# A change to a kernel

A Trainium2 kernel in Tile for eight cores. Each change is traced through the code before it is run; then its result is given, and at the end why.

## The reference

~~~python
import math
import jax, jax.numpy as jnp
from jax import lax
import numpy as np
D_MODEL = 1024
BATCH = 1
SEQ = 256
DEPTH = 2
MLA_HEADS = 8
MLA_NOPE = 64
MLA_ROPE = 32
MLA_QK = MLA_NOPE + MLA_ROPE
MLA_V = 64
Q_LORA = 384
KV_LORA = 256
ROPE_THETA = 10000.0
Q_BLOCK = 128
MLA_WIDTH = MLA_HEADS * MLA_V
HG_HEADS = 4
HG_DK = 128
HG_DV = 128
HG_CHUNK = 32
HG_KW = HG_HEADS * HG_DK
HG_WIDTH = HG_HEADS * HG_DV
D_FF = -(-8 * D_MODEL // (3 * 256)) * 256
NORM_EPS = 1e-6
IN_SPLITS = (Q_LORA, KV_LORA, MLA_ROPE, HG_KW, HG_KW, HG_WIDTH, HG_WIDTH, D_MODEL, D_MODEL)
D_IN = sum(IN_SPLITS)
kernel_name = "hybrid_mla_hgrn2_gated_merge"
def rms_norm(x, g):
    xf = x.astype(jnp.float32)
    y = xf * lax.rsqrt(jnp.mean(xf * xf, axis=-1, keepdims=True) + NORM_EPS)
    return (y * g.astype(jnp.float32)).astype(x.dtype)
def rope_tables(seq):
    pos = jnp.arange(seq, dtype=jnp.float32)
    inv_freq = 1.0 / (ROPE_THETA ** (jnp.arange(0, MLA_ROPE, 2, dtype=jnp.float32) / MLA_ROPE))
    ang = pos[:, None] * inv_freq[None, :]
    return jnp.cos(ang), jnp.sin(ang)
def apply_rope(x, cos, sin):
    half = x.shape[-1] // 2
    xf = x.astype(jnp.float32)
    x1, x2 = xf[..., :half], xf[..., half:]
    return jnp.concatenate([x1 * cos - x2 * sin, x1 * sin + x2 * cos], axis=-1).astype(x.dtype)
def mla_mixer(c_q, c_kv, k_pe, norm_cq, w_uq, norm_ckv, w_ukv, q_norm, k_norm, cos, sin):
    B, T, _ = c_q.shape
    q = (rms_norm(c_q, norm_cq) @ w_uq).reshape(B, T, MLA_HEADS, MLA_QK)
    kv = (rms_norm(c_kv, norm_ckv) @ w_ukv).reshape(B, T, MLA_HEADS, MLA_NOPE + MLA_V)
    k_nope, v = kv[..., :MLA_NOPE], kv[..., MLA_NOPE:]
    k = jnp.concatenate([k_nope, jnp.broadcast_to(k_pe[:, :, None, :], (B, T, MLA_HEADS, MLA_ROPE))], axis=-1)
    q = rms_norm(q, q_norm)
    k = rms_norm(k, k_norm)
    c, s = cos[:, None, :], sin[:, None, :]
    q = jnp.concatenate([q[..., :MLA_NOPE], apply_rope(q[..., MLA_NOPE:], c, s)], axis=-1)
    k = jnp.concatenate([k[..., :MLA_NOPE], apply_rope(k[..., MLA_NOPE:], c, s)], axis=-1)
    scale = MLA_QK ** -0.5
    outs = []
    for blk in range(T // Q_BLOCK):
        s0 = blk * Q_BLOCK
        s1 = s0 + Q_BLOCK
        qb, kb, vb = q[:, s0:s1], k[:, :s1], v[:, :s1]
        logits = jnp.einsum('bqhd,bkhd->bhqk', qb, kb).astype(jnp.float32) * scale
        mask = (s0 + jnp.arange(Q_BLOCK))[:, None] >= jnp.arange(s1)[None, :]
        logits = jnp.where(mask, logits, -jnp.inf)
        p = jax.nn.softmax(logits, axis=-1).astype(v.dtype)
        outs.append(jnp.einsum('bhqk,bkhd->bqhd', p, vb))
    return jnp.concatenate(outs, axis=1).reshape(B, T, MLA_WIDTH)
def hgrn2_mixer(q, f_logit, i, g, lb, out_norm):
    B, T, _ = q.shape
    N, C = T // HG_CHUNK, HG_CHUNK
    lbf = lb.astype(jnp.float32)
    log_f = jnp.logaddexp(jnp.log(lbf), jnp.log1p(-lbf) + jax.nn.log_sigmoid(f_logit.astype(jnp.float32)))
    k = -jnp.expm1(log_f)
    def to_chunks(a, d):
        return a.astype(jnp.float32).reshape(B, N, C, HG_HEADS, d).transpose(1, 0, 3, 2, 4)
    qc = to_chunks(q, HG_DK)
    kc = to_chunks(k, HG_DK)
    vc = to_chunks(i, HG_DV)
    bc = jnp.cumsum(to_chunks(log_f, HG_DK), axis=3)
    causal = jnp.arange(C)[:, None] >= jnp.arange(C)[None, :]
    def step(S, inp):
        qx, kx, vx, bx = inp
        b_last = bx[:, :, -1:, :]
        o_inter = jnp.einsum('bhck,bhkv->bhcv', qx * jnp.exp(bx), S)
        diff = bx[:, :, :, None, :] - bx[:, :, None, :, :]
        decay = jnp.exp(jnp.where(causal[:, :, None], diff, -jnp.inf))
        A = jnp.einsum('bhtk,bhsk,bhtsk->bhts', qx, kx, decay)
        o_intra = jnp.einsum('bhts,bhsv->bhtv', A, vx)
        S_new = jnp.exp(b_last[:, :, 0, :])[..., None] * S + jnp.einsum('bhsk,bhsv->bhkv', kx * jnp.exp(b_last - bx), vx)
        return S_new, o_inter + o_intra
    S0 = jnp.zeros((B, HG_HEADS, HG_DK, HG_DV), jnp.float32)
    _, o = lax.scan(step, S0, (qc, kc, vc, bc))
    o = o.transpose(1, 0, 3, 2, 4).reshape(B, T, HG_HEADS, HG_DV).astype(q.dtype)
    o = rms_norm(o, out_norm) * jax.nn.silu(g.reshape(B, T, HG_HEADS, HG_DV))
    return o.reshape(B, T, HG_WIDTH)
def setup_float32(seed: int = 0) -> dict:
    key = jax.random.key(0)
    ks = jax.random.split(key, 20)
    def w(k, shape, fan_in):
        return jax.random.normal(k, shape, jnp.float32) * fan_in ** -0.5
    def gain(k, shape):
        return 1.0 + 0.02 * jax.random.normal(k, shape, jnp.float32)
    L = DEPTH
    return {
        "x": jax.random.normal(ks[0], (BATCH, SEQ, D_MODEL), jnp.float32),
        "norm_mix": gain(ks[1], (L, D_MODEL)),
        "w_in": w(ks[2], (L, D_MODEL, D_IN), D_MODEL),
        "mla_norm_cq": gain(ks[3], (L, Q_LORA)),
        "mla_w_uq": w(ks[4], (L, Q_LORA, MLA_HEADS * MLA_QK), Q_LORA),
        "mla_norm_ckv": gain(ks[5], (L, KV_LORA)),
        "mla_w_ukv": w(ks[6], (L, KV_LORA, MLA_HEADS * (MLA_NOPE + MLA_V)), KV_LORA),
        "mla_q_norm": gain(ks[7], (L, MLA_QK)),
        "mla_k_norm": gain(ks[8], (L, MLA_QK)),
        "hg_lb_logits": 0.5 * jax.random.normal(ks[9], (L, HG_KW), jnp.float32),
        "hg_out_norm": gain(ks[10], (L, HG_DV)),
        "w_proj_a": w(ks[11], (L, MLA_WIDTH, D_MODEL), MLA_WIDTH),
        "w_proj_b": w(ks[12], (L, HG_WIDTH, D_MODEL), HG_WIDTH),
        "w_out": w(ks[13], (L, D_MODEL, D_MODEL), D_MODEL),
        "norm_ffn": gain(ks[14], (L, D_MODEL)),
        "w_gate": w(ks[15], (L, D_MODEL, D_FF), D_MODEL),
        "w_up": w(ks[16], (L, D_MODEL, D_FF), D_MODEL),
        "w_down": w(ks[17], (L, D_FF, D_MODEL), D_FF),
    }
def reference_float32(x, norm_mix, w_in, mla_norm_cq, mla_w_uq, mla_norm_ckv, mla_w_ukv, mla_q_norm, mla_k_norm,
              hg_lb_logits, hg_out_norm, w_proj_a, w_proj_b, w_out, norm_ffn, w_gate, w_up, w_down):
    T = x.shape[1]
    cos, sin = rope_tables(T)
    p = jax.nn.softmax(hg_lb_logits.astype(jnp.float32), axis=0)
    lower_bounds = jnp.maximum(jnp.cumsum(p, axis=0) - p[0:1], 0.0)
    offsets = [int(o) for o in np.cumsum(IN_SPLITS)[:-1]]
    for l in range(DEPTH):
        h = rms_norm(x, norm_mix[l])
        z = h @ w_in[l]
        c_q, c_kv, k_pe, hq, hf, hi, hg, g_a, g_b = jnp.split(z, offsets, axis=-1)
        y_a = mla_mixer(c_q, c_kv, k_pe, mla_norm_cq[l], mla_w_uq[l], mla_norm_ckv[l], mla_w_ukv[l],
                        mla_q_norm[l], mla_k_norm[l], cos, sin) @ w_proj_a[l]
        y_b = hgrn2_mixer(hq, hf, hi, hg, lower_bounds[l], hg_out_norm[l]) @ w_proj_b[l]
        y = jax.nn.sigmoid(g_a) * y_a + jax.nn.sigmoid(g_b) * y_b
        x = x + y @ w_out[l]
        h = rms_norm(x, norm_ffn[l])
        x = x + (jax.nn.silu(h @ w_gate[l]) * (h @ w_up[l])) @ w_down[l]
    return x
_drawn_inputs = setup_float32
def setup_float32(seed=0):
    import zlib
    import numpy as np
    out = dict(_drawn_inputs(seed))
    spreads = {}
    factors = {'mla_norm_cq': 8.0,
     'mla_norm_ckv': 8.0,
     'mla_q_norm': 8.0,
     'mla_k_norm': 8.0,
     'hg_out_norm': 5.457}
    for name, (base, spread) in spreads.items():
        noise = np.random.default_rng([zlib.crc32(name.encode()), seed]).standard_normal(out[name].shape)
        drawn = base * np.exp(spread * noise) if base else spread * noise
        out[name] = __import__('jax').numpy.asarray(drawn.astype(out[name].dtype))
    for name, factor in factors.items():
        out[name] = (out[name] * factor).astype(out[name].dtype)
    return out
def setup_inputs():
    return {k: jnp.asarray(v).astype(jnp.bfloat16) for k, v in setup_float32(0).items()}
def reference(**inputs):
    out = reference_float32(**{k: v.astype(jnp.float32) for k, v in inputs.items()})
    return jax.tree.map(lambda v: v.astype(jnp.bfloat16), out)
~~~

## The kernel

This version passes the check below. Parts that the changes do not touch are left out, as marked.

~~~python
import numpy as np
import ml_dtypes
import concourse.bass as bass
from concourse import mybir
FP32 = mybir.dt.float32
BF16 = mybir.dt.bfloat16
FP16 = mybir.dt.float16
AF = mybir.ActivationFunctionType
OP = mybir.AluOpType
AX = mybir.AxisListType
ALL8 = ("core_a", "core_b", "hbm")
GROUPS = [list(range(8))]
T = 256
EPS = 1e-6
O_CKV, O_KPE, O_HQ, O_HF, O_HI, O_HG, O_GA, O_GB = 384, 640, 672, 1184, 1696, 2208, 2720, 3744
FF_CHUNKS = [(0, 128), (128, 128), (256, 96)]
# ... lines 17 to 32 left out
def _tables():
    p = np.arange(128)
    ident = np.eye(128, dtype=np.float32)
    cneg = np.where(p[None, :] > p[:, None], -1e30, 0.0).astype(np.float32)
    hgm = np.zeros((128, 6, 64), np.float32)
    for l in range(6):
        h = 1 << l
        for c in range(64):
            b = c // h
            hgm[b * 2 * h:b * 2 * h + h, l, c] = 1.0
    pos = np.arange(T, dtype=np.float32)
    inv = (1.0 / (np.float32(10000.0) ** (np.arange(0, 32, 2, dtype=np.float32) / np.float32(32)))).astype(np.float32)
# ... lines 45 to 61 stand in the diff
    from contextlib import ExitStack
    with ExitStack() as es:
        sb = es.enter_context(tc.sbuf_pool(name="sb", bufs=1))
        ps = es.enter_context(tc.psum_pool(name="ps", bufs=1))
        _Kernel(tc, nc, ins, outs[0], sb, ps).run()
class _Plan:
# ... lines 68 to 73 stand in the diff
        i = len(self.tasks)
        deps = {}
        def dep(j, soft):
            deps[j] = deps.get(j, True) and soft
# ... lines 78 to 88 stand in the diff
            self.wr[k] = i
            self.rd[k] = []
        deps.pop(i, None)
        self.tasks.append([eng, dur, fn, list(deps), fill])
        return i
    def run(self):
        n = len(self.tasks)
        succ = [[] for _ in range(n)]
        for i, t in enumerate(self.tasks):
            for j in t[3]:
                succ[j].append(i)
        lp = [0.0] * n
        for i in range(n - 1, -1, -1):
            eng, dur = self.tasks[i][:2]
# ... lines 103 to 110 left out
        order = []
        while any(queue.values()):
            best = None
            for eng, q in queue.items():
# ... lines 115 to 117 left out
                t0 = min(max(ready[i], f) for i in q)
                c = [i for i in q if max(ready[i], f) <= t0]
                i = min(c, key=lambda j: j) if eng in ("W", "SP") else max(c, key=lambda j: (lp[j], -j))
                if best is None or (t0, i) < best[:2]:
                    best = (t0, i, eng)
            t0, i, eng = best
            queue[eng].remove(i)
            dur = self.tasks[i][1]
            free[eng] = t0 + dur
            order.append((t0, i))
            for j in succ[i]:
                ready[j] = max(ready[j], t0 + dur + self.lat(i, j))
                left[j] -= 1
                if not left[j]:
                    queue.setdefault(self.tasks[j][0], []).append(j)
# ... lines 133 to 160 stand in the diff
def _dv(n, k=1):
    return 69 + 1.04 * n + 57 * (k - 1)
def _av(n, sb=0):
    return 51 + 0.833 * n + 43 * sb
class _Kernel:
    def __init__(self, tc, nc, ins, out, sb, ps):
        self.tc, self.nc, self.ins, self.out, self.sb, self.psp = tc, nc, ins, out, sb, ps
        self.plan = _Plan()
        self.tiles = {}
        self.bank = [ps.tile([128, 512], FP32, name=f"bank{i}") for i in range(8)]
        self.W = [dict(), dict()]
        self.anchor = None
        self.anchors = {}
        self.plan_arrivals = []
    def T(self, name, shape, dt=FP32):
        if name not in self.tiles:
            self.tiles[name] = self.sb.tile(shape, dt, name=name)
        return self.tiles[name]
    def pe(self, dur, fn, r, w, fill=None):
        return self.plan.add("PE", dur, fn, r, w, fill)
    def filler(self, out):
        m, n = out.shape[0], out.shape[1]
        self.nc.tensor.matmul(out, lhsT=self.ones16[:, 0:m], rhs=self.ones16[:, 0:n], start=True, stop=True)
    def dv(self, dur, fn, r, w):
        return self.plan.add("DVE", dur, fn, r, w)
    def ac(self, dur, fn, r, w):
        return self.plan.add("ACT", dur, fn, r, w)
    def po(self, dur, fn, r, w):
        return self.plan.add("POOL", dur, fn, r, w)
    def tt(self, out, a, b, op=OP.mult):
        return self.nc.vector.tensor_tensor(out=out, in0=a, in1=b, op=op)
    def ts(self, out, a, s1, op0=OP.mult, s2=None, op1=None):
        if s2 is None:
            return self.nc.vector.tensor_scalar(out=out, in0=a, scalar1=s1, scalar2=None, op0=op0)
        return self.nc.vector.tensor_scalar(out=out, in0=a, scalar1=s1, scalar2=s2, op0=op0, op1=op1)
    def stt(self, out, a, s, b, op0=OP.mult, op1=OP.mult):
        return self.nc.vector.scalar_tensor_tensor(out=out, in0=a, scalar=s, in1=b, op0=op0, op1=op1)
    def act(self, out, in_, func, **kw):
        return self.nc.scalar.activation(out, in_, func, **kw)
    def mm(self, out, lhsT, rhs, start=True, stop=True, **kw):
        return self.nc.tensor.matmul(out, lhsT=lhsT, rhs=rhs, start=start, stop=stop, **kw)
    def rsqrt(self, out, in_):
        shp = list(in_.shape)
        n = int(np.prod(shp[1:]))
        mh = self.mh[:, 0:n]
        if len(shp) == 3:
            mh = mh.rearrange("p (a b) -> p a b", b=shp[2])
        self.nc.gpsimd.tensor_tensor(out=out, in0=in_, in1=mh, op=OP.pow)
    def exchange(self, nm, sends):
# ... lines 210 to 213 left out
        prev = self.plan_arrivals
        self.plan.add("POOL", 120, open_, prev, ["cc"])
        for k, (key, dst, src, pat, kind, rk, ns) in enumerate(sends):
# ... lines 217 to 222 left out
            self.plan.add("DMA", ns, lambda: None, [f"t:{nm}{k}"] + list(rk), [f"d:{nm}{k}"])
        def close():
            st["cm"].__exit__(None, None, None)
        self.plan.add("CLOSE", 0, close, [f"s:{nm}{k}" for k in range(len(sends))], ["cc", f"c:{nm}"])
        for k, s in enumerate(sends):
            self.plan.add("ARR", 0, lambda: None, [f"d:{nm}{k}"], [s[0]])
        self.plan_arrivals = [s[0] for s in sends]
    def wdma(self, ns, out, in_, key, eng=None):
        anchor = self.anchor
        def go():
            i = (eng or self.nc.sync).dma_start(out=out, in_=in_)
            if anchor is not None:
                self.tc.add_manual_dep(i.ins, self.anchors[anchor].ins.name,
                                       mybir.DependencyInfo(mybir.DependencyClass.Sync, mybir.DependencyReason.DATA),
# ... lines 237 to 243 stand in the diff
        return go
    def wz(self, l, name, cols, n):
        t = self.T(f"wz_{name}{l}", [128, 8, n], BF16)
        for i, (dst, c, w) in enumerate(cols):
            self.wdma(8 * max(w, 31) * 1.425, t[:, :, dst:dst + w],
                      self.ins["w_in"][l, :, bass.ds(c, w)].rearrange("(k p) n -> p k n", p=128), f"w:{name}{l}.{i}")
        self.W[l][name] = (t, [f"w:{name}{l}.{i}" for i in range(len(cols))])
    def lat_weights(self, l):
# ... lines 252 to 260 stand in the diff
        self.wz(l, "hq", [(0, self.h128 + O_HQ, 128)], 128)
    def v_weights(self, l):
        self.wz(l, "hi", [(0, self.oth + O_HI, 64), (64, self.c64 + O_HI, 64)], 128)
        self.wz(l, "hg", [(0, self.c64 + O_HG, 64)], 64)
    def gate_weights(self, l):
        self.wz(l, "ga", [(0, self.c128 + O_GA, 128)], 128)
        self.wz(l, "gb", [(0, self.c128 + O_GB, 128)], 128)
    def up_weights(self, l):
        nc, ins = self.nc, self.ins
        raw = self.T(f"wu{l}", [84, 8, 256], BF16)
        nc.gpsimd.memset(raw[:], 0.0)
        kv = ins["mla_w_ukv"][l].rearrange("(r p) n -> p r n", p=32)
        self.wdma(410, raw[0:48, :, 0:96], ins["mla_w_uq"][l].rearrange("(r p) n -> p r n", p=48), f"w:u{l}.0")
        self.wdma(182, raw[48:80, :, 96:160], kv[:, :, 0:64], f"w:u{l}.1")
        self.wdma(182, raw[48:80, :, 192:256], kv[:, :, 64:128], f"w:u{l}.2")
# ... lines 276 to 293 stand in the diff
                self.tt(gc[:, a], rt[:, :, 0:32], g)
                for hlf in range(2):
# ... lines 296 to 302 stand in the diff
        self.wdma(28, on[64:128, :], ins["hg_out_norm"][l].unsqueeze(1), f"w:on{l}")
        self.dv(69, lambda: self.ts(onf[64:128, :], on[64:128, :], -0.5), [f"w:on{l}"], [f"onf{l}"])
        nf, nff = self.T(f"nf{l}", [128, 1], BF16), self.T(f"nff{l}", [128, 1])
        self.wdma(56, nf[:], ins["norm_ffn"][l].unsqueeze(1), f"w:nf{l}")
        self.dv(69, lambda: nc.vector.tensor_copy(nff[:], nf[:]), [f"w:nf{l}"], [f"nff{l}"])
        W[l]["on"], W[l]["nf"] = onf, nff
        if l == 0:
            nm1, nm1f = self.T("nm1", [128, 1], BF16), self.T("nm1f", [128, 1])
            self.wdma(56, nm1[:], ins["norm_mix"][1, bass.ds(self.c128, 128)].unsqueeze(1), "w:nm1")
            self.dv(69, lambda: nc.vector.tensor_copy(nm1f[:], nm1[:]), ["w:nm1"], ["nm1f"])
            lbt, dl, th = self.T("lbt", [128, 2], BF16), self.T("dl", [128, 1]), self.T("lbth", [128, 1])
            hi, lo = self.T("lbhi", [128, 1]), self.T("lblo", [128, 1])
            self.wdma(112, lbt[:], ins["hg_lb_logits"][:, :].rearrange("l p -> p l"), "w:lbt")
            self.dv(69, lambda: self.tt(dl[:], lbt[:, 1:2], lbt[:, 0:1], OP.subtract), ["w:lbt"], ["dl"])
# ... lines 317 to 322 left out
    def proj_weights(self, l):
        ins = self.ins
        t = self.T(f"wab{l}", [128, 8, 128], BF16)
        self.wdma(728, t[64:128], ins["w_proj_b"][l].rearrange("(r p) n -> p r n", p=64), f"w:b{l}")
        self.wdma(728, t[0:64], ins["w_proj_a"][l].rearrange("(r p) n -> p r n", p=64), f"w:a{l}")
        self.W[l]["ab"] = t
        t = self.T(f"wo{l}", [128, 8, 128], BF16)
        self.wdma(1456, t[:], ins["w_out"][l].rearrange("(k p) n -> p k n", p=128), f"w:o{l}")
        self.W[l]["o"] = t
    def ffn_weights(self, l):
        ins = self.ins
        for nm, key in (("g", "w_gate"), ("up", "w_up")):
            t = self.T(f"w{nm}{l}", [128, 8, 352], BF16)
            self.wdma(2170, t[:], ins[key][l].rearrange("(k p) n -> p k n", p=128), f"w:{nm}{l}")
            self.W[l][nm] = t
        t = self.T(f"wd{l}", [128, 3, 1024], BF16)
        self.wdma(1590, t[:, 0:2, :], ins["w_down"][l, 0:256].rearrange("(k p) n -> p k n", p=128), f"w:d{l}.0")
        self.wdma(596, t[0:96, 2, :], ins["w_down"][l, 256:352], f"w:d{l}.1")
# ... lines 341 to 360 stand in the diff
        self.c48, self.c32, self.c4 = pid * 48, pid * 32, pid * 4
        self.c64, self.c128 = pid * 64, pid * 128
        self.h128 = (pid // 2) * 128
# ... lines 364 to 388 stand in the diff
        if l == 0:
            self.lat_weights(1)
    def load_in_ffn(self):
        self.anchor = "ffn0"
# ... lines 393 to 399 stand in the diff
        g = nc.gpsimd
        self.onesf = self.T("onesf", [8, 1])
        g.memset(self.onesf[:], 1.0)
        self.ones16 = self.T("ones16", [128, 256], FP16)
        g.memset(self.ones16[:], 1.0)
# ... lines 405 to 412 left out
        g.memset(self.g8[:], 96 * EPS)
    def norm_cols(self, src, rk, nm, bsrc=None):
        T_ = self.T
        m, rc, em = self.T("m" + nm, [128, 2]), self.T("rc" + nm, [128, 2]), self.T("em" + nm, [128, 2])
        if bsrc is not None:
            src = T_("ss" + nm, [128, 2])[:]
            self.dv(86, lambda: self.nc.vector.tensor_reduce(out=src, in_=bsrc[:].rearrange("p r c -> p c r"), op=OP.add, axis=AX.X),
                    rk, ["ss" + nm])
            rk = ["ss" + nm]
# ... lines 422 to 428 stand in the diff
    def norm_rows(self, rc, nm):
        r, r16 = self.T("r" + nm, [128, 256]), self.T("r16", [128, 2], FP16)
        pr = self.bank[7][:, 0:256]
        def bc():
            for j in range(2):
                self.mm(pr[:, j * 128:(j + 1) * 128], r16[:, j:j + 1].to_broadcast([128, 128]), self.ident16)
        self.pe(130, bc, ["r16", "w:ch"], ["b7"])
        self.ac(264, lambda: self.act(r[:], pr, AF.Copy), ["b7"], ["r" + nm])
        return r, pr
    def start(self):
        nc = self.nc
        ssq, junk = self.T("ssq0", [128, 2]), self.T("junk", [128, 2, 1024], BF16)
        for _ in range(8):
            self.filler(self.bank[7][:, 256:512])
        xg, xlo = self.T("xg0", [128, 8, 256], FP16), self.T("xlo", [128, 8, 256], FP16)
        self.xlo = xlo
        slots = [(1, 0), (2, 0), (3, 0), (4, 0), (5, 0), (6, 0)]
        for k in range(8):
            b, c = slots[k % 6]
            pt = self.bank[b][:].bitcast(BF16)[:, 2 * c:2 * c + 256]
            key = f"b{b}"
# ... lines 450 to 461 left out
    def mixer(self, l, xg, nm):
        nc, W = self.nc, self.W[l]
        V, g = nc.vector, nc.gpsimd
        T, tt, ts, stt, act, mm = self.T, self.tt, self.ts, self.stt, self.act, self.mm
        pe, dv, ac, po_ = self.pe, self.dv, self.ac, self.po
        B = self.bank
        hi = slice(64, 128)
        H = [slice(0, 128), slice(128, 256)]
        hp = l == 0
# ... lines 471 to 489 left out
        else:
            for h in range(2):
                pe(530, lambda h=h: zmm(zz[h], wl, xg, H[h]), wk("lat") + (X0, X1)[h], [zk[h]], zz[h])
        lat = T(f"lat{l}", [84, nl, 256], FP16)
        lsq = T("lsq", [84, 256], BF16)
        lst = T("lst", [128, 2, 2])
        gl = T(f"gr{l}", [84, 1])
        sm = B[7][:, 496:512]
        for h in range(2):
            if hp:
                ac(250, lambda h=h: act(lat[:, 0, H[h]], zz[h], AF.Copy, scale=gl[:]), [zk[h], f"gr{l}"], [f"lat.{h}"])
            else:
                dv(_dv(128, 2), lambda h=h: ts(lat[:, 0, H[h]], zz[h], gl[:]), [zk[h], f"gr{l}"], [f"lat.{h}"])
            if hp:
# ... lines 504 to 510 stand in the diff
        LST = T(f"LST{l}", [128, 8, 4])
        ns = 956 if hp else 478
        self.exchange(f"L{l}", [
            ("LAT.0", LAT[:, :, :, H[0]], lat[:, :, H[0]], "R p a f -> S p R a f", "repeat", ["lat.0"], ns),
            ("LAT.1", LAT[:, :, :, H[1]], lat[:, :, H[1]], "R p a f -> S p R a f", "repeat", ["lat.1"], ns),
            ("LST", LST[:], lst[:].rearrange("p j c -> p (j c)"), "R p f -> S p R f", "repeat", ["lst.0", "lst.1"], 46)])
        self.load_after_lat(l)
        if hp:
            rcol, mcol, emcol = self.norm_cols(T("ssq0", [128, 2])[:], ["ssq0.0", "ssq0.1"], nm)
        else:
            rcol, mcol, emcol = self.norm_cols(None, ["ST" + nm], nm, T("ST" + nm, [128, 8, 2]))
        r, rp = self.norm_rows(rcol, nm)
        rk = "r" + nm
        z1, z2, z3, zi = B[2][:, 0:256], B[3][:, 0:256], B[5][:, 0:256], B[4][:, 0:256]
        pe(900, lambda: zmm(z1, W["hf"][0], xg), XA + wk("hf"), ["b2"], z1)
        hfr, th = T("hfr", [128, 256]), T("thf", [128, 256])
# ... lines 527 to 551 left out
        po = B[3][:, 0:256]
# ... lines 553 to 641 left out
        UJ = [B[6][:, 0:256], B[0][:, 0:256]]
        ub = ["b6", "b0"]
        wu = W["u"][0]
        for j in range(2):
            def up(j=j):
# ... lines 647 to 662 left out
        for j in range(2):
            ac(_av(192), lambda j=j: act(SQ[:, j], UJ[j][:, 0:192], AF.Square), [ub[j]], [f"SQ.{j}"])
            dv(269, lambda j=j: V.tensor_reduce(out=g6[:, j].rearrange("p a b -> p (a b)"),
                                                in_=SQ[:, j].rearrange("p (g e) -> p g e", e=32), op=OP.add, axis=AX.X),
               [f"SQ.{j}"], [f"g6.{j}"])
        g8, ms = self.g8, T("ms", [128, 2, 2])
        dv(82, lambda: tt(g8[:, :, :, 0:3], g6[:], w6[:].rearrange("p j (a b) -> p j a b", b=3)), ["g6.0", "g6.1", "w6"], ["g8"])
        dv(86, lambda: V.tensor_reduce(out=ms[:], in_=g8[:], op=OP.add, axis=AX.X), ["g8"], ["ms"])
        rq, rkk, qs, ks = T("rq", [128, 2]), T("rk", [128, 2]), T("qs", [128, 2]), T("ks", [128, 2, 2])
        po_(664, lambda: self.rsqrt(rkk[:], ms[:, :, 1]), ["ms"], ["rk"])
        po_(664, lambda: self.rsqrt(rq[:], ms[:, :, 0]), ["ms"], ["rq"])
        dv(71, lambda: stt(qs[:], rq[:], SQ96, rc[:, :, 0]), ["rq", "rc"], ["qs"])
        def kscale():
            tt(ks[:, :, 0], rkk[:], rc[:, :, 1])
# ... lines 677 to 684 stand in the diff
        for j in range(2):
            ac(_av(64), lambda j=j: act(QK[:, 0, j, 0:64], UJ[j][:, 0:64], AF.Copy), [ub[j]], [f"Qn.{j}"])
        for j in range(2):
            X = UJ[j][:, 0:192].rearrange("p (a c) -> p a c", a=2)[:, :, 64:96]
            dv(135, lambda j=j, X=X: tt(RT[:, 0, j], X, gc[:, :, j]), [ub[j], f"gcs{l}.0", f"gcs{l}.1"], [f"RT0.{j}"])
            for hf in range(2):
                o = 1 - hf
                dv(102, lambda j=j, X=X, hf=hf, o=o: tt(RT[:, 1, j, :, hf * 16:hf * 16 + 16], X[:, :, o * 16:16 + o * 16],
                                                        gs[:, :, j, hf * 16:hf * 16 + 16]),
                   [ub[j], f"gcs{l}.0", f"gcs{l}.1"], [f"RT1.{j}.{hf}"])
            dv(135, lambda j=j: tt(QK[:, :, j, 64:96], RT[:, 0, j], RT[:, 1, j], OP.add),
               [f"RT0.{j}", f"RT1.{j}.0", f"RT1.{j}.1"], [f"Qp.{j}"])
            dv(135, lambda j=j: ts(QK[:, 1, j, 0:64], UJ[j][:, 96:160], ks[:, j, 0:1]), [ub[j], "ks"], [f"Kn.{j}"])
        dv(135, lambda: tt(QK[:, 1, :, 64:96], QK[:, 1, :, 64:96], ks[:, :, 1:2].to_broadcast([128, 2, 32])), ["Qp.0", "Qp.1", "ks"], ["Kp"])
        sg = {}
# ... lines 700 to 710 left out
        pt = [(B[b][0:96, 0:256] if hp else B[b][:].bitcast(FP16)[0:96, 0:256]).rearrange("p (j t) -> p j t", j=2) for b in (5, 4)]
# ... lines 712 to 733 left out
        tb = ["b5", "b4"]
# ... lines 735 to 790 left out
    def resid(self, delta, dk, gain, gk, nm):
        T = self.T
        H = [slice(0, 128), slice(128, 256)]
# ... lines 794 to 796 left out
        for h in range(2):
# ... lines 798 to 801 left out
            self.dv(160, lambda h=h: self.ts(xo[:, H[h]], xn[:, H[h]], gain[:]), [f"xn{nm}.{h}", gk], [f"xgo.{h}"])
            self.ac(200, lambda h=h: self.act(sq[:, H[h]], xn[:, H[h]], AF.Square), [f"xn{nm}.{h}"], [f"xsq.{h}"])
        if gain is None:
# ... lines 805 to 807 left out
        p1, st = self.bank[7][:, 0:2], T("st", [128, 2])
        for h in range(2):
            self.pe(40, lambda h=h: self.mm(p1[:, h:h + 1], sq[:, H[h]], self.onesb[:]), [f"xsq.{h}"], ["b7"])
        self.dv(70, lambda: self.nc.vector.tensor_copy(st[:], p1), ["b7"], ["st"])
        XG, ST = T("XG" + nm[0], [128, 8, 256], FP16), T("ST" + nm, [128, 8, 2])
        self.exchange("X" + nm, [
            (f"XG{nm}.{h}", XG[:, :, H[h]], xo[:, H[h]], "R p f -> S p R f", "repeat", [f"xgo.{h}"], 728) for h in range(2)] + [
# ... lines 815 to 878 stand in the diff
        for h in range(2):
            def total(h=h):
                for R in range(8):
                    mm(pr[h], self.ident16, RV[:, h, R, :], R == 0, R == 7)
            self.pe(530, total, [f"RV.{h}"], [f"b{2 + h}"], pr[h])
        return self.resid(pr, ["b2", "b3"], T("nm1f", [128, 1]) if l == 0 else None, "nm1f", f"f{l}")
    def finish(self, xb):
        nc, T = self.nc, self.T
        FO, fo = T("FO", [128, 2, 8, 128], BF16), T("fo", [128, 2, 128], BF16)
        pt = [self.bank[b][:].bitcast(BF16)[:, 0:128] for b in (4, 5)]
        for j in range(2):
            self.pe(70, lambda j=j: nc.tensor.transpose(pt[j], xb[:, j * 128:(j + 1) * 128], self.identb), [f"xnf1.{j}"], [f"b{4 + j}"])
            self.dv(130, lambda j=j: nc.vector.tensor_copy(fo[:, j, :], pt[j]), [f"b{4 + j}"], [f"fo.{j}"])
# ... lines 892 to 897 left out
    def own_x(self):
        px = self.bank[5][:].bitcast(BF16)[:, 0:256]
        xres = self.T("xres0", [128, 256])
        def tr():
            for j in range(2):
                self.nc.tensor.transpose(px[:, j * 128:(j + 1) * 128], self.xown[:, j, :], self.identb)
# ... lines 904 to 906 left out
    def run(self):
        self.consts()
        self.load()
        xg, nm = self.start(), "x0"
        for l in range(2):
            xg = self.mixer(l, xg, nm)
            xg = self.ffn(l, xg, f"a{l}")
            nm = f"f{l}"
        self.finish(xg)
        self.plan.filler = self.filler
# ... lines 917 to 919 left out
~~~

## The check

Each version is built for the chip and then run in the instruction-level simulator with its race detector on. The run must end, and the outputs must be finite and agree with the reference within bounds. A version can fail by a data race, a semaphore race, a deadlock, NaN or inf, wrong values, a read of memory that it has not written, or a refusal by the build. The simulator fills memory that was never written with NaN and refuses most reads of bytes that still belong to an earlier tile. Tile gives a tile its slot at its first write; tiles of one tag take their slots in the order in which the code first writes them, while other ready work may be reordered; a deadlock over slots is found when the kernel is built. The race detector takes semaphore waits and drains, with what follows from them, as order. Queue order serves between TensorE's matmuls and transposes, except in the row-tile case below; on another engine it does not order a compute instruction's write after an earlier compute instruction's read, whatever the distance. It also counts as data races, when nothing orders them, two engines on one PSUM bank and 32-partition quadrant, reads included; two matmuls from different row tiles of one tiling mode into one bank and quadrant; and two Pool instructions in which different Q7 cores both read or both write the same 16 partitions, the cores being counted from each operand's start partition. A wait on an engine's compute instruction covers its earlier compute instructions. Most reads of SBUF or PSUM bytes last written under another tensor's name are refused, padding included.

## Change 1, to the kernel above

~~~diff
--- before.py
+++ after.py
@@ -45,17 +45,18 @@
     ang = pos[:, None] * inv[None, :]
     cs = np.concatenate([np.cos(ang), np.cos(ang), -np.sin(ang), np.sin(ang)], axis=1).astype(np.float32)
     rope = np.ascontiguousarray(cs.reshape(2, 128, 64).transpose(1, 0, 2))
-    h16 = np.concatenate([ident, hgm.reshape(128, 384)], axis=1).astype(np.float16)
-    b16 = np.concatenate([ident, cneg], axis=1).astype(ml_dtypes.bfloat16)
     sel = np.zeros((128, 2), np.float32)
     sel[0:48, 0] = 1.0
     sel[48:80, 1] = 1.0
-    b16 = np.concatenate([b16, sel.astype(ml_dtypes.bfloat16)], axis=1)
     kpe = np.zeros((4, 8, 32), np.float32)
     for r in range(8):
         for i in range(4):
             kpe[i, r, r * 4 + i] = 1.0
-    return h16, b16, rope, ident, kpe.astype(ml_dtypes.bfloat16)
+    bf = ml_dtypes.bfloat16
+    parts = [rope.reshape(128, 128), ident, ident.astype(np.float16), hgm.reshape(128, 384).astype(np.float16),
+             cneg.astype(bf), sel.astype(bf)]
+    blob = np.concatenate([np.ascontiguousarray(p).view(np.uint16) for p in parts], axis=1).view(bf)
+    return ident.astype(bf), blob, kpe.astype(bf)
 SQ96 = 96.0 ** 0.5
 def kernel(tc, ins, outs):
     nc = tc.nc
@@ -68,6 +69,7 @@
     LAT = {"PE": 200, "DVE": 130, "ACT": 145, "POOL": 120, "SEND": 400, "DMA": 340, "W": 900, "SP": 600}
     def __init__(self):
         self.tasks = []
+        self.war = []
         self.wr = {}
         self.rd = {}
     def add(self, eng, dur, fn, r=(), w=(), fill=None):
@@ -78,11 +80,15 @@
         for k in r:
             if k in self.wr:
                 dep(self.wr[k], False)
+        war = []
         for k in w:
             if k in self.wr:
                 dep(self.wr[k], False)
+                war.append(self.wr[k])
             for j in self.rd.get(k, ()):
                 dep(j, False)
+                war.append(j)
+        self.war.append(war)
         for k in r:
             self.rd.setdefault(k, []).append(i)
         for k in w:
@@ -133,28 +139,23 @@
         assert len(order) == n
         self.order = order
         pes = [(t0, i) for t0, i in order if self.tasks[i][0] == "PE"]
-        extra = {}
-        end = 1500.0
+        pos = {i: k for k, (_, i) in enumerate(order)}
+        after = {}
+        end, prev = 1500.0, None
         for t0, i in pes:
-            fill = self.tasks[i][4]
-            if fill is not None and t0 - end > 700:
-                extra[i] = int((t0 - end - 500) * 0.65 / 110)
-            end = t0 + self.tasks[i][1]
-        after = {}
-        prev = None
-        for t0, i in pes:
-            if i in extra:
-                after.setdefault(prev, []).append(i)
-            prev = i
+            dur, fill = self.tasks[i][1], self.tasks[i][4]
+            if fill is not None and prev is not None and t0 - end > 600:
+                if all(pos[j] < pos[prev] for j in self.war[i]):
+                    after.setdefault(prev, []).append((fill, int((t0 - end - 400) * 0.7 / 110)))
+            if dur >= 100 or prev is None:
+                end, prev = t0 + dur, i
+            if fill is not None:
+                end = t0 + dur
         for _, i in order:
-            if self.tasks[i][0] == "PE" and i == pes[0][1]:
-                self.fill_all(after.get(None, ()), extra)
             self.tasks[i][2]()
-            self.fill_all(after.get(i, ()), extra)
-    def fill_all(self, which, extra):
-        for i in which:
-            for _ in range(extra[i]):
-                self.filler(self.tasks[i][4])
+            for fill, n in after.get(i, ()):
+                for _ in range(n):
+                    self.filler(fill)
     def lat(self, i, j):
         a, b = self.tasks[i][0], self.tasks[j][0]
         return 0 if a == b == "PE" else self.LAT.get(a, 0)
@@ -237,7 +238,7 @@
                                        reason="weights after")
         if anchor is not None and ("sp:" + anchor) not in self.plan.wr:
             self.plan.add("SP", 0, lambda: None, ["an:" + anchor], ["sp:" + anchor])
-        self.plan.add("W", ns, go, ["sp:" + anchor] if anchor is not None else [], [key])
+        self.plan.add("W", max(ns, 420), go, ["sp:" + anchor] if anchor is not None else [], [key])
     def mark(self, name, task_fn):
         def go():
             self.anchors[name] = task_fn()
@@ -252,9 +253,10 @@
         nc, ins = self.nc, self.ins
         self.wz(l, "lat", [(0, self.c48, 48), (48, self.c32 + O_CKV, 32), (80, self.c4 + O_KPE, 4)], 84)
         gb, gr = self.T(f"grb{l}", [84, 1], BF16), self.T(f"gr{l}", [84, 1])
-        nc.gpsimd.memset(gb[:], 1.0)
-        self.wdma(20, gb[0:48, :], ins["mla_norm_cq"][l].unsqueeze(1), f"w:grb{l}.0")
-        self.wdma(14, gb[48:80, :], ins["mla_norm_ckv"][l].unsqueeze(1), f"w:grb{l}.1")
+        if l:
+            nc.gpsimd.memset(gb[:], 1.0)
+            self.wdma(20, gb[0:48, :], ins["mla_norm_cq"][l].unsqueeze(1), f"w:grb{l}.0")
+            self.wdma(14, gb[48:80, :], ins["mla_norm_ckv"][l].unsqueeze(1), f"w:grb{l}.1")
         self.dv(69, lambda: nc.vector.tensor_copy(gr[:], gb[:]), [f"w:grb{l}.0", f"w:grb{l}.1"], [f"gr{l}"])
     def q_weights(self, l):
         self.wz(l, "hf", [(0, self.h128 + O_HF, 128)], 128)
@@ -276,18 +278,20 @@
         self.wdma(14, raw[80:84, :, 160:192], self.kpe_t[:, :, :], f"w:u{l}.3")
         self.W[l]["u"] = (raw, [f"w:u{l}.{i}" for i in range(4)])
         qn = self.T(f"qn{l}", [128, 2, 96], BF16)
-        self.wdma(137, qn[:, 0, :], ins["mla_q_norm"][l:l + 1, :].to_broadcast([128, 96]), f"w:qn{l}.0")
-        self.wdma(137, qn[:, 1, :], ins["mla_k_norm"][l:l + 1, :].to_broadcast([128, 96]), f"w:qn{l}.1")
+        if l:
+            self.wdma(137, qn[:, 0, :], ins["mla_q_norm"][l:l + 1, :].to_broadcast([128, 96]), f"w:qn{l}.0")
+            self.wdma(137, qn[:, 1, :], ins["mla_k_norm"][l:l + 1, :].to_broadcast([128, 96]), f"w:qn{l}.1")
         V = nc.vector
-        qf, gk, gc2 = self.T(f"qf{l}", [128, 2, 96]), self.T(f"gk{l}", [96, 1]), self.T(f"gkc{l}", [64, 2], BF16)
+        qf, gk, gkr = self.T(f"qf{l}", [128, 2, 96]), self.T(f"gk{l}", [96, 1]), self.T(f"gkr{l}", [1, 64])
         self.W[l]["gk"] = gk
         nc.gpsimd.memset(gk[:], 1.0)
-        self.wdma(20, gc2[:, 0:1], ins["mla_q_norm"][l, 0:64].unsqueeze(1), f"w:gkc{l}.0")
-        self.wdma(20, gc2[:, 1:2], ins["mla_k_norm"][l, 0:64].unsqueeze(1), f"w:gkc{l}.1")
-        self.dv(70, lambda: self.tt(gk[0:64, :], gc2[:, 0:1], gc2[:, 1:2]), [f"w:gkc{l}.0", f"w:gkc{l}.1"], [f"gk{l}"])
         gc, gs = self.T(f"gc{l}", [128, 2, 2, 32]), self.T(f"gs{l}", [128, 2, 2, 32])
         rt = self.rope
         self.dv(169, lambda: V.tensor_copy(qf[:], qn[:]), [f"w:qn{l}.0", f"w:qn{l}.1"], [f"qf{l}"])
+        gp = self.bank[7][0:64, 500:501]
+        self.dv(70, lambda: self.tt(gkr[:], qf[0:1, 0, 0:64], qf[0:1, 1, 0:64]), [f"qf{l}"], [f"gkr{l}"])
+        self.pe(40, lambda: self.mm(gp, gkr[:], self.onesf[0:1, :]), [f"gkr{l}"], ["b7"])
+        self.dv(70, lambda: V.tensor_copy(gk[0:64, :], gp), ["b7"], [f"gk{l}"])
         for a in range(2):
             def gains(a=a):
                 g = qf[:, a, 64:96].unsqueeze(1).to_broadcast([128, 2, 32])
@@ -296,7 +300,7 @@
                     o = 1 - hlf
                     g2 = qf[:, a, 64 + o * 16:80 + o * 16].unsqueeze(1).to_broadcast([128, 2, 16])
                     self.tt(gs[:, a, :, hlf * 16:hlf * 16 + 16], rt[:, :, 32 + hlf * 16:48 + hlf * 16], g2)
-            self.dv(340, gains, [f"qf{l}", "w:rope"], [f"gcs{l}.{a}"])
+            self.dv(340, gains, [f"qf{l}", "w:ch"], [f"gcs{l}.{a}"])
     def small(self, l):
         nc, ins, W = self.nc, self.ins, self.W
         on, onf = self.T(f"on{l}", [128, 1], BF16), self.T(f"onf{l}", [128, 1])
@@ -341,20 +345,26 @@
         self.W[l]["d"] = t
     def load(self):
         nc, ins = self.nc, self.ins
-        h16, b16, rope, ident, kpe = _tables()
+        ident, blob, kpe = _tables()
         x = ins["x"]
+        act_q = nc.scalar
         self.xt = self.T("xt", [128, 2, 1024], BF16)
         nm8 = self.T("nm8", [8, 128], BF16)
-        self.cb = self.T("cb", [128, 258], BF16)
-        self.wdma(200, self.cb[:], nc.inline_tensor(b16, name="tb16")[:, :], "w:cb")
-        self.wdma(800, self.xt[:, 0, :], x[0, 0:128, :], "w:x0")
-        self.wdma(20, nm8[:], ins["norm_mix"][0].rearrange("(k p) -> k p", p=128), "w:nm8", nc.scalar)
-        self.wdma(800, self.xt[:, 1, :], x[0, 128:256, :], "w:x1")
+        self.wdma(20, nm8[:], ins["norm_mix"][0].rearrange("(k p) -> k p", p=128), "w:nm8", act_q)
+        gb = self.T("grb0", [84, 1], BF16)
+        nc.gpsimd.memset(gb[:], 1.0)
+        self.wdma(20, gb[0:48, :], ins["mla_norm_cq"][0].unsqueeze(1), "w:grb0.0", act_q)
+        self.wdma(14, gb[48:80, :], ins["mla_norm_ckv"][0].unsqueeze(1), "w:grb0.1", act_q)
+        qn = self.T("qn0", [128, 2, 96], BF16)
+        self.wdma(137, qn[:, 0, :], ins["mla_q_norm"][0:1, :].to_broadcast([128, 96]), "w:qn0.0", act_q)
+        self.wdma(137, qn[:, 1, :], ins["mla_k_norm"][0:1, :].to_broadcast([128, 96]), "w:qn0.1", act_q)
+        self.cb = self.T("cb", [128, 128], BF16)
+        self.wdma(100, self.cb[:], nc.inline_tensor(ident, name="tident")[:, :], "w:cb")
+        for j in range(2):
+            self.wdma(800, self.xt[:, j, :], x[0, j * 128:(j + 1) * 128, :], f"w:x{j}")
         pn = self.bank[7][:].bitcast(BF16)[:, 0:8]
         self.nmf = self.T("nmf", [128, 8])
         self.identb = self.cb[:, 0:128]
-        self.cneg = self.cb[:, 128:256]
-        self.sel = self.cb[:, 256:258]
         self.pe(100, lambda: nc.tensor.transpose(pn, nm8[:], self.cb[0:8, 0:8]), ["w:nm8", "w:cb"], ["b7"], self.bank[7][:, 256:512])
         self.dv(73, lambda: nc.vector.tensor_copy(self.nmf[:], pn), ["b7"], ["nmf"])
         pid = nc.sync.partition_id()
@@ -364,25 +374,24 @@
         self.oth = self.h128 + self.h128 + 64 - self.c64
         self.lat_weights(0)
         self.q_weights(0)
-        self.ch = self.T("ch", [128, 512], FP16)
-        self.wdma(364, self.ch[:], nc.inline_tensor(h16, name="th16")[:, :], "w:ch")
-        self.rope = self.T("rope", [128, 2, 64])
-        self.wdma(199, self.rope[:], nc.inline_tensor(rope, name="trope")[:, :, :], "w:rope")
+        bl = self.T("blob", [128, 1154], BF16)
+        self.wdma(820, bl[:], nc.inline_tensor(blob, name="tblob")[:, :], "w:ch")
+        self.rope = bl[:, 0:256].bitcast(FP32).rearrange("p (j c) -> p j c", j=2)
+        self.idf = bl[:, 256:512].bitcast(FP32)
+        self.ident16 = bl[:, 512:640].bitcast(FP16)
+        self.hgm = bl[:, 640:1024].bitcast(FP16).rearrange("p (l c) -> p l c", l=6)
+        self.cneg = bl[:, 1024:1152]
+        self.sel = bl[:, 1152:1154]
         self.kpe_t = nc.inline_tensor(kpe, name="tkpe")
         self.up_weights(0)
-        self.ident16 = self.ch[:, 0:128]
-        self.hgm = self.ch[:, 128:512].rearrange("p (l c) -> p l c", l=6)
-        self.idf = self.T("idf", [128, 128])
-        self.ident_np = ident
     def load_after_lat(self, l):
         ins = self.ins
         self.anchor = f"lst{l}"
         if l == 0:
             self.v_weights(0)
-            self.wdma(199, self.idf[:], self.nc.inline_tensor(self.ident_np, name="tidf")[:, :], "w:idf")
             self.xown = self.T("xown", [128, 2, 128], BF16)
             self.wdma(364, self.xown[:], ins["x"][0, :, bass.ds(self.c128, 128)].rearrange("(j p) d -> p j d", p=128), "w:xown")
-            self.gate_weights(l)
+        self.gate_weights(l)
         self.small(l)
         self.proj_weights(l)
         self.ffn_weights(l)
@@ -393,7 +402,6 @@
         self.q_weights(1)
         self.v_weights(1)
         self.up_weights(1)
-        self.gate_weights(1)
     def consts(self):
         nc = self.nc
         nc.scalar.preload_act_table_set("exp_and_others")
@@ -422,7 +430,7 @@
         self.dv(70, lambda: self.ts(m[:], src, 1.0 / 1024, OP.mult, EPS, OP.add), rk, ["m" + nm])
         r16 = self.T("r16", [128, 2], FP16)
         self.po(664, lambda: self.rsqrt(r16[:], m[:]), ["m" + nm], ["r16"])
-        if nm[0] != "a":
+        if True:
             self.po(664, lambda: self.rsqrt(rc[:], m[:]), ["m" + nm], ["rc" + nm])
         self.dv(70, lambda: self.ts(em[:], m[:], EPS), ["m" + nm], ["em" + nm])
         return rc, m, em
@@ -504,7 +512,7 @@
                 dv(_dv(128, 2), lambda h=h: stt(lat[:, 1, H[h]], zz[h], gl[:], lat[:, 0, H[h]], OP.mult, OP.subtract),
                    [zk[h], f"lat.{h}"], [f"lat.{h}"])
             ac(_av(128), lambda h=h: act(lsq[:, H[h]], zz[h], AF.Square), [zk[h]], [f"lsq.{h}"])
-            pe(30, lambda h=h: mm(sm[:, 2 * h:2 * h + 2], lsq[:, H[h]], self.sel[0:84, :]), [f"lsq.{h}"], ["b7"])
+            pe(30, lambda h=h: mm(sm[:, 2 * h:2 * h + 2], lsq[:, H[h]], self.sel[0:84, :]), [f"lsq.{h}", "w:ch"], ["b7"])
             go = lambda h=h: tt(lst[:, h], sm[:, 2 * h:2 * h + 2], self.cmean[:])
             dv(73, self.mark(f"lst{l}", go) if h else go, ["b7"], [f"lst.{h}"] + ([f"an:lst{l}"] if h else []))
         LAT = T(f"LAT{l}", [84, 8, nl, 256], FP16)
@@ -677,8 +685,8 @@
             tt(ks[:, :, 1], rkk[:], rcol[:])
         dv(142, kscale, ["rk", "rc", "rc" + nm], ["ks"])
         qdt = FP32 if hp else FP16
-        qid = self.idf[:] if hp else self.ident16
-        idk = "w:idf" if hp else "w:ch"
+        qid = self.idf if hp else self.ident16
+        idk = "w:ch"
         QK = T(f"QK{l}", [128, 2, 2, 96], qdt)
         RT = T("RT", [128, 2, 2, 2, 32])
         gc, gs = T(f"gc{l}", [128, 2, 2, 32]), T(f"gs{l}", [128, 2, 2, 32])
@@ -815,64 +823,60 @@
             ("ST" + nm, ST[:], st[:], "R p f -> S p R f", "repeat", ["st"], 23)])
         return XG
     def ffn(self, l, xg, nm):
-        nc, W, T, tt, mm = self.nc, self.W[l], self.T, self.tt, self.mm
-        V, g, B = nc.vector, nc.gpsimd, self.bank
+        nc, W, T, mm = self.nc, self.W[l], self.T, self.mm
+        V, B = nc.vector, self.bank
         H = [slice(0, 128), slice(128, 256)]
-        XK = [f"XG{nm}.0", f"XG{nm}.1"]
-        cols = self.norm_cols(None, ["ST" + nm], nm, T("ST" + nm, [128, 8, 2]))
-        r, rp = self.norm_rows(cols[0], nm)
-        rk = "r" + nm
-        slot = {("g", 0): 0, ("g", 1): 6, ("g", 2): 1, ("up", 0): 2, ("up", 1): 3, ("up", 2): 5}
-        hd, sg = T("hd", [128, 3, 256], FP16), T("sgate", [128, 3, 256])
-        def chunk(p, w, c0, n, c):
-            for k in range(8):
-                i = mm(p[0:n, c], w[:, k, c0:c0 + n], xg[:, k, c], k == 0, k == 7)
-            return i
-        def put(nmw, m, halves):
-            c0, n = FF_CHUNKS[m]
-            b = slot[nmw, m]
-            p, keys = B[b][:, 0:256], [f"b{b}"]
-            if halves:
-                for h in range(2):
-                    fn = lambda h=h: chunk(p, W[nmw], c0, n, H[h])
-                    if (nmw, m, h, l) == ("g", 0, 0, 0):
-                        fn = self.mark("ffn0", fn)
-                        self.pe(530, fn, [XK[h], f"w:{nmw}{l}"], keys + ["an:ffn0"], p)
-                    else:
-                        self.pe(530, fn, [XK[h], f"w:{nmw}{l}"], keys, p if (m, h) == (0, 0) else None)
-            else:
-                self.pe(900, lambda: chunk(p, W[nmw], c0, n, slice(0, 256)), XK + [f"w:{nmw}{l}"], keys)
-            return p, keys, n
-        for m in range(3):
-            p, keys, n = put("g", m, m < 2)
-            gr, th = T(f"gr_{m % 2}", [128, 256]), T(f"gth_{m % 2}", [128, 256])
-            rr, rkm = (r[:], rk)
-            self.dv(335, lambda p=p, n=n, gr=gr, rr=rr: tt(gr[0:n], p[0:n, :], rr[0:n]), keys + [rkm], [f"fgr{m % 2}"])
-            self.ac(307, lambda n=n, gr=gr, th=th: self.act(th[0:n], gr[0:n], AF.Tanh, scale=0.5), [f"fgr{m % 2}"], [f"fth{m % 2}"])
-            self.dv(335, lambda n=n, gr=gr, th=th: self.stt(th[0:n], th[0:n], 1.0, gr[0:n], OP.add, OP.mult), [f"fgr{m % 2}"], [f"fth{m % 2}"])
-            self.po(620, lambda n=n, m=m, th=th: g.tensor_tensor(out=sg[0:n, m, :], in0=th[0:n], in1=r[0:n], op=OP.mult),
-                    [f"fth{m % 2}", rk], [f"fsg{m}"])
+        ST, ss = T("ST" + nm, [128, 8, 2]), T("ss" + nm, [128, 2])
+        m, m4, r2, rh = T("fm", [128, 2]), T("fm4", [128, 2]), T("fr2", [128, 2]), T("frh", [128, 2])
+        self.dv(86, lambda: V.tensor_reduce(out=ss[:], in_=ST[:].rearrange("p r c -> p c r"), op=OP.add, axis=AX.X),
+                ["ST" + nm], ["ss" + nm])
+        self.dv(70, lambda: self.ts(m4[:], ss[:], 4.0 / 1024, OP.mult, 4 * EPS, OP.add), ["ss" + nm], ["fm4"])
+        self.po(664, lambda: self.rsqrt(rh[:], m4[:]), ["fm4"], ["frh"])
+        self.dv(70, lambda: self.ts(m[:], ss[:], 1.0 / 1024, OP.mult, EPS, OP.add), ["ss" + nm], ["fm"])
+        self.dv(80, lambda: V.reciprocal(r2[:], m[:]), ["fm"], ["fr2"])
+        gb, ub, tb = ["b0", "b1"], ["b6", "b2"], ["b5", "b3"]
+        bank = {f"b{i}": B[i] for i in range(8)}
+        hdt = T("hdT", [128, 3, 256], FP16)
+        for h in range(2):
+            pg, pu = bank[gb[h]][:, 0:352], bank[ub[h]][:, 0:352]
+            pt = bank[tb[h]][:].bitcast(FP16)[:, 0:384].rearrange("p (m t) -> p m t", m=3)
+            th, hd = T(f"fth{h}", [128, 352]), T(f"fhd{h}", [128, 352], FP16)
+            def proj(p, w, h=h):
+                for k in range(8):
+                    i = mm(p, xg[:, k, H[h]], w[:, k, :], k == 0, k == 7)
+                return i
+            fn = lambda pg=pg, proj=proj: proj(pg, W["g"])
+            first = (l, h) == (0, 0)
+            self.pe(1180, self.mark("ffn0", fn) if first else fn, [f"XG{nm}.{h}", f"w:g{l}"],
+                    [gb[h]] + (["an:ffn0"] if first else []), pg[:, 0:256])
+            self.pe(1180, lambda pu=pu, proj=proj: proj(pu, W["up"]), [f"XG{nm}.{h}", f"w:up{l}"], [ub[h]])
+            self.ac(_av(352) + 93, lambda h=h, pg=pg, th=th: self.act(th[:], pg, AF.Tanh, scale=rh[:, h:h + 1]), [gb[h], "frh"], [f"fth.{h}"])
+            self.dv(_dv(352), lambda pg=pg, th=th: self.stt(th[:], th[:], 1.0, pg, OP.add, OP.mult), [gb[h]], [f"fth.{h}"])
+            self.dv(_dv(352, 2), lambda h=h, pu=pu, th=th, hd=hd: self.stt(hd[:], th[:], r2[:, h:h + 1], pu), [ub[h], f"fth.{h}", "fr2"], [f"fhd.{h}"])
+            def tr(hd=hd, pt=pt):
+                for m_, (c0, n) in enumerate(FF_CHUNKS):
+                    nc.tensor.transpose(pt[0:n, m_, :], hd[:, c0:c0 + n], self.ident16)
+            self.pe(180, tr, [f"fhd.{h}", "w:ch"], [tb[h]])
+            self.ac(264, lambda h=h, pt=pt: self.act(hdt[:, 0:2, H[h]], pt[:, 0:2, :], AF.Copy), [tb[h]], [f"hdT.{h}a"])
+            self.dv(150, lambda h=h, pt=pt: V.tensor_copy(hdt[0:96, 2, H[h]], pt[0:96, 2, :]), [tb[h]], [f"hdT.{h}b"])
         if l == 0:
             self.load_in_ffn()
-        for m in range(3):
-            p, keys, n = put("up", m, False)
-            self.dv(335, lambda p=p, n=n, m=m: tt(hd[0:n, m, :], p[0:n, :], sg[0:n, m, :]), keys + [f"fsg{m}"], [f"hd{m}"])
         PF, RV = T("PF", [128, 2, 8, 128], FP16), T("RV", [128, 2, 8, 128], FP16)
-        banks = {(0, 0): (4, ["b4"]), (0, 1): (0, ["b0"]), (1, 0): (6, ["b6"]), (1, 1): (1, ["b1"])}
+        banks = {(0, 0): 4, (0, 1): 0, (1, 0): 6, (1, 1): 1}
         for h in range(2):
             for q in range(2):
-                b, keys = banks[h, q]
+                b = banks[h, q]
                 pf = B[b][:].rearrange("p (s t) -> p s t", s=4)
                 def down(h=h, q=q, pf=pf):
                     for s in range(4):
                         S = q * 4 + s
-                        for m, (c0, n) in enumerate(FF_CHUNKS):
-                            mm(pf[:, s, :], W["d"][0:n, m, S * 128:(S + 1) * 128], hd[0:n, m, H[h]], m == 0, m == 2)
-                self.pe(720, down, ["hd0", "hd1", "hd2", f"w:d{l}.0", f"w:d{l}.1"], keys)
+                        for m_, (c0, n) in enumerate(FF_CHUNKS):
+                            mm(pf[:, s, :], W["d"][0:n, m_, S * 128:(S + 1) * 128], hdt[0:n, m_, H[h]], m_ == 0, m_ == 2)
+                self.pe(800, down, [f"hdT.{h}a", f"hdT.{h}b", f"w:d{l}.0", f"w:d{l}.1"], [f"b{b}"])
                 if q:
-                    self.ac(478, lambda h=h, pf=pf: self.act(PF[:, h, 4:8], pf, AF.Copy), keys, [f"PF.{h}1"])
+                    self.ac(478, lambda h=h, pf=pf: self.act(PF[:, h, 4:8], pf, AF.Copy), [f"b{b}"], [f"PF.{h}1"])
                 else:
-                    self.dv(598, lambda h=h, pf=pf: V.tensor_copy(PF[:, h, 0:4], pf), keys, [f"PF.{h}0"])
+                    self.dv(598, lambda h=h, pf=pf: V.tensor_copy(PF[:, h, 0:4], pf), [f"b{b}"], [f"PF.{h}0"])
         self.exchange(f"R{l}", [
             (f"RV.{h}", RV[:, h], PF[:, h], "R p S f -> S p R f", "rearrange", [f"PF.{h}0", f"PF.{h}1"], 728) for h in range(2)])
         pr = [B[2][:, 0:128], B[3][:, 0:128]]
~~~

### Trace

1. Hunks in order.
 - `_tables`: four constant tables become one `blob` plus bf16 `ident`.
 - `_Plan.add` and `run`: a `war` list per task, and a new filler placement.
 - `wdma`: a minimum planned duration.
 - `lat_weights`, `up_weights`: layer 0 loads move to `load`; `gk` comes from an fp32 matmul into bank 7 column 500.
 - `load`: `cb` becomes [128,128], `blob` is [128,1154], five DMAs go to `nc.scalar`.
 - `load_after_lat`, `load_in_ffn`: `gate_weights(1)` moves.
 - `norm_cols`: condition becomes true.
 - `mixer`: keys become `w:ch`.
 - `ffn`: token-major, banks 0, 1, 6, 2, then transposes in 5 and 3, then `down` in 4, 0, 6, 1.

2. Blob layout. `rope.reshape(128,128)` fp32 viewed as uint16 gives 256 columns, `ident` fp32 256, fp16 ident 128, `hgm` 384, `cneg` 128, `sel` 2. The sum is 1154, as in `bl`. The views start at 0, 256, 512, 640, 1024 and 1152, which matches. The row is 2308 bytes, a multiple of 4, and the fp32 views start at bytes 0 and 512, so the Trainium skill's SBUF rule on element-aligned starts holds. `p (j c)` with j=2 restores [128,2,64].
 Could fp32 low halves look like bf16 NaN? Some rope words may, but the DMA has bf16 on both sides and does not cast, and every compute read uses the right view: `self.rope` and `self.idf` as FP32. A check on raw DMA words is not shown; this stays a small risk.

3. Writers of the moved constants. `sel` gains `"w:ch"`, and `gains` waits on `"w:ch"`. `qid = self.idf` with `idk = "w:ch"`. Readers of `cneg` and `hgm` lie in lines left out and may name another key. What orders them in the plan? `norm_rows` reads `"w:ch"` in its `bc` task, and `sel` gates `LST`; attention and its mask come after the latents that feed on `LST`. The blob is therefore written in code order before the mask, and Tile tracks the actual bytes. `hgm` has always come with `ident16` under `w:ch`. The `pn` transpose reads `cb[0:8, 0:8]`, still identity, and `identb` is `cb[:, 0:128]`.

4. Layer 0 gains. `T("grb0")` and `T("qn0")` are created in `load` and found again by name in `lat_weights(0)` and `up_weights(0)`. The memset of `gb` is emitted before the DMAs into rows 0:48 and 48:80, so rows 80:84 hold 1.0 when `tensor_copy(gr[:], gb[:])` reads all 84. The keys `w:grb0.0`, `.1`, `w:qn0.0`, `.1` are written in `load`, before the tasks that name them. `self.rope` is assigned before `self.up_weights(0)` executes `rt = self.rope`. All closed.

5. `gk`. `self.tt(gkr[:], qf[0:1, 0, 0:64], qf[0:1, 1, 0:64])` has both SBUF inputs on partition 0. The matmul has lhsT [1,64] and rhs `onesf[0:1,:]` [1,1], both fp32, giving [64,1], as `gp` is. `onesf` is [8,1], set to 1.0 in `consts`, which `run` calls before `load`.
 Does column 500 collide with `sm`? `sm` is 496:512 but its writes cover 496 to 499. All plan tasks shown on this bank name `"b7"`, so the plan orders them. `start=True` clears bits, not data, by the Trainium skill's PSUM page, and each group shown on bank 7 is a single matmul. Its rows begin at row 0, as do those of `pn` and the `sm` matmuls, so no different row tile appears in printed code. The product of two bf16 gains is exact in fp32, so `gk` keeps its value. `gk[64:96]` stays at the memset 1.0.

6. Fillers. Each filler writes the `fill` region of task i and is emitted after `prev`, which is now the last PE task of duration at least 100. Could it destroy live data?
 `war` holds the last writer of each written key and its readers since. The guard `all(pos[j] < pos[prev] for j in self.war[i])` requires all of them emitted before `prev`. If `prev` itself wrote that bank, pos is not smaller and no filler goes in. Short PE tasks between `prev` and i on another bank do not matter; one on the same bank would be in `war` or ordered before it, which blocks the filler.
 Task i then begins with start=True. For the first PE task `prev` is None and nothing is added. For `pn`, `gp` at column 500 comes after it through `b7`. The dimensions `pg[:, 0:256]` and `pr[h]` fit `ones16` [128,256]. `fill_all` has no caller left in the loop. Closed.

7. `ffn` projection. `mm(p, xg[:, k, H[h]], w[:, k, :])` contracts 128 rows for 8 trips, k=0 starting and k=7 stopping; the output is 128 tokens by 352 fp32, 1408 bytes, within a 2048-byte bank. For h=0 banks 0 and 6 serve, for h=1 banks 1 and 2. `proj` binds `h=h`, and the lambdas bind `pg`, `pu` and `proj`. It returns the last matmul, so `mark("ffn0", fn)` records an instruction. `an:ffn0` is written before `load_in_ffn` adds loads.

8. Scales. `p1[:, h:h+1]` has tokens on partitions, so `ST` reduced over r gives [128,2] with column h for half h, which matches `rh[:, h:h + 1]`. `m4` is 4(mean+eps), so `rh` is r/2 and the ACT takes tanh(r·g/2). Then `(th+1)*pg` times `r2` = 1/m = r², times `pu`. The removed code formed (tanh+1)·(r·g)·r·u, the same product. The absent factor one half is equally absent there, so whatever compensates it elsewhere still fits.
 Operands: `in1=pg` or `pu` is the single PSUM input, `th` and `r2` are SBUF. GpSimd's `rsqrt` touches only SBUF.

9. Transposes. `hd[:, c0:c0+n]` fp16 goes to `pt[0:n, m_, :]` in an fp16 view at byte offsets 0, 256 and 512. The count of 128 is even and runs are 4-byte aligned, which the Trainium skill's PSUM page needs for 2-byte transposes. The last chunk fills 96 rows; the copies read `pt[:, 0:2]` over 128 rows and `pt[0:96, 2]`, so nothing unwritten is read. `down` reads `hdt[0:n, m_, ...]` with n=96 for m_=2, and waits on both `hdT.{h}a` and `hdT.{h}b`.

10. ACT and DVE both read bank 5 (or 3) after the transposes, with no plan dependency between them. Is this a bank conflict? They are two views of one bank tensor, and Tile orders any same-bank pair of two engines within a tensor, reads included. The tanh and the next `stt` on `pg` are moreover chained through `fth.{h}`. No race remains.

11. Bank reuse: `down` at (0,1) takes b0 after `pg` of h=0, whose readers named `b0`; (1,0) takes b6 after `pu`; (1,1) takes b1. `total` takes b2 and b3 after `pu` and `pt` of h=1. The plan dependencies and Tile both cover them. For layer 1, `hdT`, `fth` and `fhd` are reused under the same keys and names.

12. Loads. `gate_weights(1)` now follows `self.anchor = "lst1"` in `load_after_lat(1)`, as `small(1)` already did; `mark` sets that anchor in layer 1's latent block, earlier in the graph. The call precedes the gate projections if these sit where layer 0's must, since layer 0 used the same place. The plan adds edges only to earlier tasks, so no cycle arises. Space: `hd`, `sgate`, `gr_*`, `gth_*` (8704 bytes) give way to about 5760 bytes, so it shrinks.

13. No fault was found. The riskiest new access is the pair of ACT and DVE reads of one transpose bank, closed by Tile's same-bank ordering; next is the filler placement, closed by the `war` guard. Unseen users of the old constant names and raw NaN-like words in the blob leave some doubt. The forecast is a pass.

Verdict before the run: it passes the check (chance of passing: 82 in 100).

### Result

The version produced NaN or inf.

~~~text
concourse.bass_interp.WorkerFailure: Worker process crashed during simulation: 1 (exit code 1), 2 (exit code 1), 3 (exit code 1), 4 (exit code 1), 5 (exit code 1), 6 (exit code 1), 7 (exit code 1), 8 (exit code 1)
Worker 1 raised bass_rust.NonfiniteError: tblob has 172 nan elements, 0.1164428076256499%
(The other workers' errors are in this exception's `raised`, and on stderr.)
~~~

## Trying a fix

Step 2 of the trace named this word-level risk and passed over it. `tblob` is the `blob` of 128 x 1154 = 147712 bf16 words, and 172 of them are 0.11644 percent, the share in the message. `.view(bf)` declares raw halves as numbers. Low halves of fp32 `rope` words are arbitrary: a cosine just below 1, 0x3F7FFFFF, has the low half 0xFFFF, a bf16 NaN. The change's concatenation set this off; before it each table had its own dtype. The repair has to give the one DMA a dtype in which every stored word is finite. As fp32 the row is 577 words: `rope` and `ident` are themselves, and a pair of narrow values has a high half from 0, 1 or -1e30, never an all-ones exponent. Source and tile both become fp32, so nothing is cast. The other inline tables, `tident` and `tkpe`, hold true bf16 values.

~~~diff
--- before.py
+++ after.py
@@ -56,5 +56,5 @@
     parts = [rope.reshape(128, 128), ident, ident.astype(np.float16), hgm.reshape(128, 384).astype(np.float16),
              cneg.astype(bf), sel.astype(bf)]
-    blob = np.concatenate([np.ascontiguousarray(p).view(np.uint16) for p in parts], axis=1).view(bf)
+    blob = np.concatenate([np.ascontiguousarray(p).view(np.uint16) for p in parts], axis=1).view(np.float32)
     return ident.astype(bf), blob, kpe.astype(bf)
 SQ96 = 96.0 ** 0.5
@@ -375,12 +375,13 @@
         self.lat_weights(0)
         self.q_weights(0)
-        bl = self.T("blob", [128, 1154], BF16)
+        bl = self.T("blob", [128, 577])
+        bl16, blb = bl[:].bitcast(FP16), bl[:].bitcast(BF16)
         self.wdma(820, bl[:], nc.inline_tensor(blob, name="tblob")[:, :], "w:ch")
-        self.rope = bl[:, 0:256].bitcast(FP32).rearrange("p (j c) -> p j c", j=2)
-        self.idf = bl[:, 256:512].bitcast(FP32)
-        self.ident16 = bl[:, 512:640].bitcast(FP16)
-        self.hgm = bl[:, 640:1024].bitcast(FP16).rearrange("p (l c) -> p l c", l=6)
-        self.cneg = bl[:, 1024:1152]
-        self.sel = bl[:, 1152:1154]
+        self.rope = bl[:, 0:128].rearrange("p (j c) -> p j c", j=2)
+        self.idf = bl[:, 128:256]
+        self.ident16 = bl16[:, 512:640]
+        self.hgm = bl16[:, 640:1024].rearrange("p (l c) -> p l c", l=6)
+        self.cneg = blb[:, 1024:1152]
+        self.sel = blb[:, 1152:1154]
         self.kpe_t = nc.inline_tensor(kpe, name="tkpe")
         self.up_weights(0)
~~~

The blob keeps its 2308 bytes per row; only its declared dtype changes. The fp32 slices 0:128 and 128:256 and the narrow views cover the same bytes as before, and no fp32 word is NaN or inf. Narrow pairs can be subnormal as fp32, which a copy without a cast should leave alone. The crash may have hidden a fault in the new feed-forward part, the fillers or left-out readers of the constants. That keeps some doubt; a pass is likelier. Chance of passing: 83 in 100.

The patched version passed the check.

The run confirms that the fp32 declaration lets `tblob` through and that no second fault stood behind it in this check; the patched version was not run on a chip. The patch quiets the check: the same 2308 bytes per row reach the same views, so the program does as before. It adds no order and gives up no part of the change. Which words were NaN is not shown by the run.

## Why change 1 failed

The deciding rule comes from the message: the simulator tests what a DMA reads in the dtype of the view that reads it, and the DMA reads `tblob` without a bitcast, so as bf16. Before the change that protected these lines: the rope table and the fp32 identity each went over as fp32, and the 16-bit tables held values of their own dtype.

On a chip the bf16-to-bf16 DMA copies without a cast and every engine reads the right view, so only the checker objects.

The trace in hindsight. Step 2 went wrong. It asked "Could fp32 low halves look like bf16 NaN?", answered "Some rope words may", and then closed on "the DMA has bf16 on both sides and does not cast". That shows that the bytes arrive intact. It does not show that a checker accepts them. "A check on raw DMA words is not shown; this stays a small risk" assumed without ground that the values are tested only where they are computed with, although the check fails a version for "NaN or inf" and sets no such limit.

The printed table settles the arithmetic. Small positions at the lowest frequencies give cosines just under 1. At position 2 and the lowest frequency the cosine is about 1 - 6.3e-8, which rounds to the largest fp32 below 1. NaN patterns were therefore certain and not merely possible. Step 13 carried the doubt forward and still ranked the ACT and DVE bank reads as the riskiest access.

To carry over. When fp32 constants are packed into a tensor declared as a 16-bit float, test every 16-bit word as that dtype for NaN and inf patterns, the low halves above all, since the simulator judges a DMA's read in the dtype of its view, and a DMA that reads the tensor without a bitcast reads it in its declared dtype. Packing the 16-bit parts into an fp32 tensor needs the same test in the other direction.
